# A change to a kernel

A Trainium2 kernel in raw Bass. Each change is traced through the code before it is run; then its result is given, and at the end why.

## The inputs

From the reference program:

~~~python
D_MODEL = 1024
BATCH = 1
SEQ = 256
DEPTH = 2
CHUNK = 64
EPS = 1e-6
PLE_DIM = 256
BRANCH_W = 512
N_BRANCH = 3
GLA_HEADS = 4
GLA_DK = 64
GLA_DV = 128
GLA_RANK = 16
GLA_TAU = 16.0
SB_HEADS = 8
SB_HD = 64
SB_QBLOCK = 128
SWA_QHEADS = 8
SWA_KVHEADS = 2
SWA_GROUP = SWA_QHEADS // SWA_KVHEADS
SWA_HD = 64
SWA_WINDOW = 128
SWA_NCHUNKS = SWA_WINDOW // CHUNK
REL_BUCKETS = 32
REL_MAX_DIST = 128
D_FF = 4 * D_MODEL
IN_SPLITS = (
    GLA_HEADS * GLA_DK,
    GLA_HEADS * GLA_DK,
    GLA_HEADS * GLA_DV,
    GLA_HEADS * GLA_DV,
    GLA_RANK,
    SB_HEADS * SB_HD,
    SB_HEADS * SB_HD,
    SB_HEADS * SB_HD,
    SWA_QHEADS * SWA_HD,
    SWA_KVHEADS * SWA_HD,
    SWA_KVHEADS * SWA_HD,
    N_BRANCH * D_MODEL,
)
IN_WIDTH = sum(IN_SPLITS)
kernel_name = "hybrid_gla_stickbreak_swa_block"
_drawn_inputs = setup_inputs
def setup_inputs(seed: int = 0) -> dict:
    key = jax.random.key(seed)
    ks = jax.random.split(key, 18)
    f32 = jnp.float32
    def nrm(k, shape, scale):
        return jax.random.normal(k, shape, f32) * scale
    return {
        "x": nrm(ks[0], (BATCH, SEQ, D_MODEL), 1.0),
        "p": nrm(ks[1], (DEPTH, BATCH, SEQ, PLE_DIM), 1.0),
        "norm_mix": 1.0 + nrm(ks[2], (DEPTH, D_MODEL), 0.05),
        "w_in": nrm(ks[3], (DEPTH, D_MODEL, IN_WIDTH), D_MODEL ** -0.5),
        "w_a2": nrm(ks[4], (DEPTH, GLA_RANK, GLA_HEADS * GLA_DK), GLA_RANK ** -0.5),
        "b_a": nrm(ks[5], (DEPTH, GLA_HEADS * GLA_DK), 0.1),
        "gla_norm": 1.0 + nrm(ks[6], (DEPTH, GLA_HEADS * GLA_DV), 0.05),
        "sinks": nrm(ks[7], (DEPTH, SWA_QHEADS), 1.0),
        "rel_bias": nrm(ks[8], (REL_BUCKETS, SWA_QHEADS), 0.5),
        "w_branch": nrm(ks[9], (DEPTH, N_BRANCH, BRANCH_W, D_MODEL), BRANCH_W ** -0.5),
        "w_out": nrm(ks[10], (DEPTH, D_MODEL, D_MODEL), D_MODEL ** -0.5),
        "norm_mlp": 1.0 + nrm(ks[11], (DEPTH, D_MODEL), 0.05),
        "w_up": nrm(ks[12], (DEPTH, D_MODEL, D_FF), D_MODEL ** -0.5),
        "w_down": nrm(ks[13], (DEPTH, D_FF, D_MODEL), D_FF ** -0.5),
        "norm_ple": 1.0 + nrm(ks[14], (DEPTH, D_MODEL), 0.05),
        "w_ple": nrm(ks[15], (DEPTH, PLE_DIM, D_MODEL), PLE_DIM ** -0.5),
        "w_ple_gate": nrm(ks[16], (DEPTH, D_MODEL, D_MODEL), D_MODEL ** -0.5),
        "norm_final": 1.0 + nrm(ks[17], (D_MODEL,), 0.05),
    }
def setup_inputs(seed=0):
    import zlib
    import numpy as np
    out = dict(_drawn_inputs(seed))
    spreads = {}
    factors = {'b_a': 3.446, 'gla_norm': 2.852, 'sinks': 8.0, 'norm_ple': 6.916}
    for name, (base, spread) in spreads.items():
        noise = np.random.default_rng([zlib.crc32(name.encode()), seed]).standard_normal(out[name].shape)
        drawn = base * np.exp(spread * noise) if base else spread * noise
        out[name] = __import__('jax').numpy.asarray(drawn.astype(out[name].dtype))
    for name, factor in factors.items():
        out[name] = (out[name] * factor).astype(out[name].dtype)
    return out
~~~

## The kernel

This version passes the check below. Parts that the changes do not touch are left out, as marked.

~~~python
import math
from contextlib import ExitStack
import numpy as np
import concourse.bass as bass
from concourse import mybir
F32 = mybir.dt.float32
F32R = mybir.dt.float32r
I32 = mybir.dt.int32
ALU = mybir.AluOpType
ACT = mybir.ActivationFunctionType
AX = mybir.AxisListType
P = 128
D, S, DEPTH = 1024, 256, 2
DT = D // P
RB = S // P
CHUNK, NC = 64, S // 64
EPS = 1e-6
PLE = 256
BW = 512
BT = BW // P
FF = 4 * D
FT = FF // P
REL_BUCKETS, REL_MAX = 32, 128
SPLITS = dict(qa=256, ka=256, va=512, ra=512, alr=16, qb=512, kb=512, vb=512, qc=512, kc=128, vc=128, gate=3 * D)
# ... lines 25 to 28 left out
IN_WIDTH = _c
RANK = 16
SCALE = 64 ** -0.5
TAU = 16.0
MASKED = -3e38
UNITS = []
UNIT_OF = {}
def _add(name, *units):
    UNIT_OF[name] = len(UNITS)
    UNITS.extend(units)
def _cols(matrix, sub, kt, first, width, step):
    return [(matrix, sub, 0, kt, c, step) for c in range(first, first + width, step)]
# ... lines 41 to 51 left out
_add("ple", ("w_ple", None, 0, PLE // P, 0, D))
_add("pleg", *_cols("w_ple_gate", None, DT, 0, D, 256))
U = len(UNITS)
KIND = [max((n for n in UNIT_OF if UNIT_OF[n] <= u), key=lambda n: UNIT_OF[n]) for u in range(U)]
WITHIN = [u - UNIT_OF[KIND[u]] for u in range(U)]
DOWN_K = FT // DT
ROW_MAJOR = ("va", "vb")
BY_VECTOR = ("qa", "ka", "branch0", "branch1", "branch2", "out", "up", "down", "pleg")
GROUPS = []
for _u in range(U):
    _k = KIND[_u]
    if _k == "ple" or (_k == "down" and WITHIN[_u] % DOWN_K != DOWN_K - 1):
        continue
    _e = "vector" if _k in BY_VECTOR else "scalar"
    if _k.startswith("branch"):
        GROUPS += [(_u, 2 * WITHIN[_u], _e), (_u, 2 * WITHIN[_u] + 1, _e)]
    elif _k == "down":
        GROUPS.append((_u, WITHIN[_u] // DOWN_K, _e))
    else:
        GROUPS.append((_u, WITHIN[_u], _e))
G = len(GROUPS)
ENDS = [1 + KIND[u].startswith("branch") + 3 * (KIND[u] == "ple") for u in range(U)]
DONE = [sum(ENDS[:u + 1]) for u in range(U)]
GROUPS_OF = {u: [g for g in range(G) if GROUPS[g][0] == u] for u in range(U)}
GROUP_DONE = [DONE[GROUPS[g][0]] - (g != GROUPS_OF[GROUPS[g][0]][-1]) for g in range(G)]
ORDINAL = [sum(1 for h in range(g + 1) if GROUPS[h][2] == GROUPS[g][2]) for g in range(G)]
N_FREED = {e: sum(1 for g in GROUPS if g[2] == e) for e in ("scalar", "vector")}
RAW = 3
SPLIT = 3
BANKS = 2
V_BA, V_GLA, V_MLP, V_PLE, V_MIX, V_SINK = 0, 2, 6, 14, 22, 30
NV = 38
TURNED = 30
VECTORS = ((V_BA, 2, "b_a"), (V_GLA, 4, "gla_norm"), (V_MLP, 8, "norm_mlp"), (V_PLE, 8, "norm_ple"), (V_MIX, 8, "norm_mix"))
ROUNDS = 4
TILE = 384
SPLIT_FIRST = [UNIT_OF["out"] + n for n in range(3)] + [10, 11]
WIN_LOGITS = [10, 13, 17, 21]
WIN_TURN = [12, 15, 19, 23]
WIN_OUT = [13, 16, 20, 24]
STICK_LOGITS = [14, 18, 22, 27]
STICK_BETWEEN = [16, 20, 24, 29]
STICK_OUT = [17, 21, 25, 30]
def t5_bucket(rel):
    half = REL_BUCKETS // 2
    exact = half // 2
    ret = half if rel > 0 else 0
    n = abs(rel)
    if n < exact:
        return ret + n
    large = exact + int(np.float32(np.log(np.float32(n) / np.float32(exact)))
                        / np.float32(math.log(REL_MAX / exact)) * np.float32(half - exact))
    return ret + min(large, half - 1)
WIN = 192
RELS = 320
C_ID, C_TRI, C_SB, C_GLA, C_SCAN = 0, 128, 256, 384, 512
C_KEEP = 768
C_WIN, C_HOT = 768, 768 + WIN
C_ALL = C_HOT + RELS
# ... lines 111 to 125 left out
    def __init__(self, sem, per_layer):
        self.sem, self.per_layer = sem, per_layer
    def now(self, i, n):
        return i * self.per_layer + (self.per_layer + n)
    def past(self, i, n):
        return i * self.per_layer + n
def build(nc, A, out):
    with ExitStack() as ctx:
        region = None
        def sb(name, shape, dt=F32, where=None):
            return (where or ctx).enter_context(nc.sbuf_tensor(name, shape, dt))
        def sem(name):
            return ctx.enter_context(nc.semaphore(name))
        pair = [ctx.enter_context(nc.psum_tensor(f"pair{j}", [P, 2, 512], F32)) for j in range(4)]
        M = [pair[b // 2][:, b % 2, :] for b in range(6)]
        ring = [pair[3][:, b, :] for b in range(BANKS)]
# ... lines 142 to 171 left out
        ident = const[:, C_ID:C_ID + P]
# ... lines 173 to 221 left out
        go = h[:, 0:4, :]
# ... lines 223 to 226 left out
        toep_dram = nc.dram_tensor("toeplitz", (8, RELS), F32, kind="Internal").ap()
        load_x = [sem(f"load_x{half}") for half in range(2)]
        load_ident, load_vec, load_rel, load_late, load_fin = (sem("load_" + n) for n in ("ident", "vec", "rel", "late", "fin"))
        setup_pe, setup_act, setup_dve, setup_pool = (sem(n) for n in ("setup_pe", "setup_act", "setup_dve", "setup_pool"))
# ... lines 231 to 252 left out
        sig = {n: Signal(sem(n), c) for n, c in per.items() if c}
        def freed(e, i, g, last_layer=False):
            s = sig["freed_" + GROUPS[g][2]]
            e.wait_ge(s.sem, s.past(i, ORDINAL[g]) if last_layer else s.now(i, ORDINAL[g]))
        def on(e, name, i, n):
            e.wait_ge(sig[name].sem, sig[name].now(i, n))
        def before(e, name, i, n):
            e.wait_ge(sig[name].sem, sig[name].past(i, n))
        def alone(e):
            e.sem_inc(waited, 1)
        def tick(ins, name):
            return ins.then_inc(sig[name].sem, 1)
        block = ctx.enter_context(nc.Block())
        @block.sync
        def _(sp):
# ... lines 268 to 287 left out
            s = sig["products_done"]
            sp.wait_ge(s.sem, s.past(DEPTH, DONE[UNIT_OF["ple"] - 1]))
            sp.dma_start(fin_g[:], A["norm_final"].unsqueeze(0).broadcast_to([P, D])).then_inc(load_fin, 16)
            for n in range(2 * RB):
# ... lines 292 to 297 left out
        def _(pe):
            def three(dst, hi, lo, m_hi, m_lo, start, stop):
                nc.tensor.matmul(dst, hi, m_hi, start=start, stop=False, skip_group_check=True)
                nc.tensor.matmul(dst, hi, m_lo, start=False, stop=False, skip_group_check=True)
                return nc.tensor.matmul(dst, lo, m_hi, start=False, stop=stop, skip_group_check=True)
            def mm(dst, lhsT, rhs, start=True, stop=True):
                return nc.tensor.matmul(dst, lhsT, rhs, start=start, stop=stop, skip_group_check=True)
            pe.wait_ge(load_ident, 16)
# ... lines 306 to 311 left out
            pe.wait_ge(load_vec, 16 * len(VECTORS))
            nc.tensor.transpose(M[4][:, 0:DEPTH * TURNED], vec_rows[:], ident[0:DEPTH * TURNED, 0:DEPTH * TURNED]).then_inc(setup_pe, 1)
            pe.wait_ge(load_rel, 32)
            mm(M[5][0:8, 0:RELS], rel_w[:], set_c[0:REL_BUCKETS, WIN:WIN + RELS]).then_inc(setup_pe, 1)
            with pe.Fori(0, DEPTH) as i:
                def mean_of_squares(n):
                    e = pe
                    if n == 0:
                        before(e, "sq_sum_ready", i, 6)
                        before(e, "squares", i, 12)
                    else:
                        on(e, "sq_sum_ready", i, 2 * n)
                        on(e, "squares", i, 4 * n)
                    for j, t in enumerate((sq_sum[:, 0], sq_sum[:, 1], sq[:, 0], sq[:, 1])):
                        last = mm(M[5][:, 0:S], mean_d[:], t, start=j == 0, stop=j == 3)
                    tick(last, "mean_done")
                def unit(u):
# ... lines 329 to 337 left out
                    elif kind.startswith("branch"):
                        b = int(kind[-1])
                        a_hi, a_lo = o_hi[b], o_lo[b]
                        if n == 0:
                            on(pe, f"o_lo_ready{b}", i, 1 if b == 0 else ROUNDS)
                    elif kind == "down":
                        a_hi, a_lo = u_hi, u_lo
                    elif kind == "ple":
                        a_hi, a_lo = p_hi, p_lo
                        on(pe, "p_hi_ready", i, 1)
                        on(pe, "p_lo_ready", i, 1)
                    groups = GROUPS_OF[u]
                    for j in range(w // 256):
                        if kind == "ple":
                            dst = M[j]
                        else:
                            g = groups[j] if groups else GROUPS_OF[u + DOWN_K - 1 - n % DOWN_K][0]
                            dst = ring[g % BANKS]
                            if kind != "down" or n % DOWN_K == 0:
                                if g >= BANKS:
                                    freed(pe, i, g - BANKS)
                                else:
                                    freed(pe, i, max(v for v in range(G) if v % BANKS == g), last_layer=True)
                        first = kind != "down" or n % DOWN_K == 0
                        end = kind != "down" or n % DOWN_K == DOWN_K - 1
                        for k in range(kt):
                            if j == 0 and n == 0:
                                if k % 2:
                                    pass
                                elif kind == "qa":
                                    before(pe, "x_lo_ready", i, 8 + k // 2 + 1)
                                elif kind in ("up", "pleg"):
                                    on(pe, "x_lo_ready", i, (0 if kind == "up" else 4) + k // 2 + 1)
                                elif kind == "va":
                                    on(pe, "h_lo_ready", i, k // 2 + 1)
                                elif kind == "out":
                                    on(pe, "merged_lo", i, k // 2 + 1)
                            if kind == "down" and n < DOWN_K and k % 2 == 0:
                                on(pe, "u_lo_ready", i, (n * DT + k) // 2 + 1)
                            for m in range(2):
                                st = first and k == 0 and m == 0
                                sp_ = end and k == kt - 1
                                if kind in ROW_MAJOR:
                                    break
                                c = j * 256 + m * P
                                last = three(dst[:, m * S:(m + 1) * S], hi[:, k, c:c + P], lo[:, k, c:c + P],
                                             a_hi[:, k0 + k, :], a_lo[:, k0 + k, :], st, sp_)
                            if kind in ROW_MAJOR:
                                for b in range(RB):
                                    last = three(dst[:, b * S:(b + 1) * S],
                                                 a_hi[:, k, b * P:(b + 1) * P], a_lo[:, k, b * P:(b + 1) * P],
                                                 hi[:, k, :], lo[:, k, :], k == 0 and b == 0, k == kt - 1)
                        if j < w // 256 - 1:
                            tick(last, "products_done")
                    tick(last, "products_done")
                for u in range(U):
                    if u == 1:
                        mean_of_squares(0)
                        on(pe, "alr_weights_ready", i, 1)
                        for k in range(DT):
                            last = mm(M[0][0:RANK, 0:S], w_alr[:, k, :], x[:, k, :], k == 0, k == DT - 1)
                        tick(last, "alr_done")
                    if u == UNIT_OF["up"] + 1:
                        mean_of_squares(1)
                    if u == UNIT_OF["pleg"] + 1:
                        mean_of_squares(2)
                    if u == 2:
                        on(pe, "alr_ready", i, 1)
                        for t in range(2):
                            last = mm(M[1][:, t * S:(t + 1) * S], w_a2[:, t * P:(t + 1) * P], alr[:])
                        tick(last, "decay_done")
                    if u == 5:
                        on(pe, "gla_dve", i, 8)
                        for b in range(RB):
                            for t in range(2):
                                last = nc.tensor.transpose(M[0][:, (b * 2 + t) * P:(b * 2 + t + 1) * P], k_a[:, t, b * P:(b + 1) * P], ident)
                        tick(last, "kend_turned")
                        for e in range(2):
                            for t in range(2):
                                for b in range(RB):
                                    r = slice(64 * e, 64 * e + 64)
                                    last = mm(M[2 + e][:, (t * 2 + b) * P:(t * 2 + b + 1) * P], k_dec[r, t, b * P:(b + 1) * P], q_a[r, t, b * P:(b + 1) * P])
                        tick(last, "scores_done")
                    if u == 6:
# ... lines 422 to 424 left out
                        for c in range(3):
                            r = slice(64 * (c % 2), 64 * (c % 2) + 64)
                            for t in range(2):
                                for e in range(2):
                                    at = ((c // 2) * 2 + t) * P
                                    last = mm(M[4 + c % 2][64 * e:64 * e + 64, at:at + P], k_row[r, c // 2, t, 64 * e:64 * e + 64],
                                              v_a[r, c // 2, (2 * t + e) * P:(2 * t + e + 1) * P])
                        tick(last, "dstate_done")
                    if u == 8:
                        on(pe, "gla_dve", i, 15)
                        for e in range(2):
                            for t in range(2):
                                hd = 2 * t + e
                                for b in range(RB):
                                    dst = M[2 + e]
                                    at = t * S + b * P
                                    mm(dst[:, at:at + P], v_a[:, b, hd * P:(hd + 1) * P], a_t[:, e, t, b, :], True, False)
                                    for c in range(max(2 * b, 1), 2 * b + 2):
                                        r = slice(64 * e, 64 * e + 64)
                                        last = mm(dst[:, t * S + c * CHUNK:t * S + (c + 1) * CHUNK], state[r, c - 1, t, :],
                                                  q_a[r, t, c * CHUNK:(c + 1) * CHUNK], False, c == 2 * b + 1)
                        tick(last, "gla_out_done")
# ... lines 447 to 546 left out
        def split_of(u):
            return (False, DONE[u - SPLIT]) if u >= SPLIT else (True, DONE[max(v for v in range(U) if v % SPLIT == u)])
        @block.scalar
        def _(act):
            copy = nc.scalar.activation
            act.dma_start(ident, A["constants"][:, C_ID:C_ID + P]).then_inc(load_ident, 16)
            for c0, n, name in VECTORS:
                act.dma_start(vec_rows[DEPTH * c0:DEPTH * (c0 + n), :], A[name].rearrange("l (a p) -> (l a) p", p=P)).then_inc(load_vec, 16)
            act.preload_act_table_set("natural_log_exp_and_others")
            def square(j, last_sum):
                if j >= 2:
                    act.wait_ge(sig["sq_sum_ready"].sem, last_sum)
                tick(copy(sq_sum if j == 0 else sq, x[:, 2 * j:2 * j + 2, :], ACT.Square), "squares")
            def high_of_x(j, m):
                dst, g = ((h_hi, vec[:, V_MLP:V_MLP + DT]), (h_hi, vec[:, V_PLE:V_PLE + DT]), (m_hi, g_next[:]))[m]
                for k in (2 * j, 2 * j + 1):
                    last = copy(dst[:, k, :], x[:, k, :], ACT.Copy, scale=g[:, k:k + 1])
                tick(last, "x_hi_ready")
# ... lines 565 to 568 left out
            act.wait_ge(setup_pe, 4 + 1)
            copy(vecs[:, 0:DEPTH * TURNED], M[4][:, 0:DEPTH * TURNED], ACT.Copy).then_inc(setup_act, 1)
            act.wait_ge(setup_dve, 2)
            for j in range(4):
                high_of_x(j, 2)
            square(2, sig["sq_sum_ready"].now(-1, 4 + 1))
            with act.Fori(0, DEPTH) as i:
                def split(u):
                    past, n = split_of(u)
                    s = sig["products_done"]
                    act.wait_ge(s.sem, s.past(i, n) if past else s.now(i, n))
                    r = landed[u % RAW]
                    act.wait_ge(r.sem, r.now(i, 16 * (u // RAW + 1)))
                    tick(copy(w_hi[u % SPLIT][:], raw[u % RAW][:], ACT.Copy), "hi_ready")
                def norm(n):
                    on(act, "var_ready", i, n + 1)
                    tick(copy(n_y[:], n_v[:], ACT.Ln), "root_started")
                    on(act, "root_started", i, 2 * n + 1)
                    tick(copy(n_y[:], n_y[:], ACT.Exp, scale=-0.5), "root_started")
                def high_of_h():
                    for j in range(4):
                        on(act, "h_ready", i, 2 * j + 2)
                        tick(copy(h_hi[:, 2 * j:2 * j + 2, :], h[:, 2 * j:2 * j + 2, :], ACT.Copy), "h_hi_ready")
                def empty_late(g):
                    u, n, engine = GROUPS[g]
                    kind = KIND[u]
                    f = sig["freed_vector"]
                    if kind == "branch2":
                        on(act, "merged", i, 5 + n)
                        tick(copy(m_hi[:, 2 * n:2 * n + 2, :], h[:, 2 * n:2 * n + 2, :], ACT.Copy), "merged_hi")
                    if kind == "up":
                        act.wait_ge(f.sem, f.now(i, ORDINAL[g]))
                        if n:
                            on(act, "u_lo_ready", i, n)
                        tick(copy(u_sq[:], relu[:, n % 2, :], ACT.Square), "u_sq_ready")
                        tick(copy(u_hi[:, 2 * n:2 * n + 2, :], relu[:, n % 2, :], ACT.Square), "u_hi_ready")
                    m = {"out": 0, "down": 1, "pleg": 2}.get(KIND[u])
                    if m is not None and not (m == 2 and n == 3):
                        square(n, sig["sq_sum_ready"].now(i, 2 * m + n - 1))
                def empty(g):
                    u, n, engine = GROUPS[g]
                    kind = KIND[u]
                    src = ring[g % BANKS]
                    two = src.rearrange("p (k n) -> p k n", k=2)
                    if engine == "vector":
                        f = sig["freed_vector"]
                        if kind in ("out", "down"):
                            act.wait_ge(f.sem, f.now(i, ORDINAL[g]))
                            high_of_x(n, 0 if kind == "out" else 1)
                        if kind == "pleg":
                            act.wait_ge(f.sem, f.now(i, ORDINAL[g]))
                            buf = q_b[:, 2 * (n % 2):2 * (n % 2) + 2, :]
                            tick(copy(buf, buf, ACT.Sigmoid), "ple_gate_ready")
                            on(act, "x_ready", i, n + 1)
                            high_of_x(n, 2)
                        return
                    on(act, "products_done", i, GROUP_DONE[g])
                    if kind == "kcvc":
                        for kv in range(2):
                            for half in range(2):
                                copy(k_c[64 * half:64 * half + 64, kv, :], src[64 * kv:64 * kv + 64, 0:S], ACT.Copy)
                        last = copy(v_c_t, src[:, S:2 * S], ACT.Copy)
                    else:
                        if kind.startswith("gate"):
                            b = int(kind[-1])
                            if b:
                                on(act, "freed_vector", i, ORDINAL[GROUPS_OF[UNIT_OF[f"branch{b - 1}"] + n // 2][n % 2]])
                            else:
                                on(act, "o_hi_ready0", i, 1)
                        dst = {"qa": lambda: q_a[:], "ka": lambda: k_a[:], "qb": lambda: q_b[:, 2 * n:2 * n + 2, :],
                               "kb": lambda: k_b[:, 2 * n:2 * n + 2, :], "qc": lambda: q_c[:, 2 * n:2 * n + 2, :],
                               "ra": lambda: r_t[:, 2 * n:2 * n + 2, :], "va": lambda: v_a[:, :, 256 * n:256 * n + 256],
                               "vb": lambda: v_b[:, :, 256 * n:256 * n + 256]}.get(kind, lambda: gate[:, 2 * n:2 * n + 2, :])()
                        last = copy(dst, two, ACT.Copy)
                    tick(last, "freed_scalar")
                split(0)
                split(1)
                square(3, sig["sq_sum_ready"].past(i, 6))
                act.preload_act_table_set("natural_log_exp_and_others")
                for u in range(U + 1):
                    if u == 1:
                        norm(0)
                        high_of_h()
                    if u == UNIT_OF["up"] + 1:
                        norm(1)
                    if u == UNIT_OF["pleg"] + 1:
                        split(u + 2)
                        norm(2)
                    if u and u - 1 in SPLIT_FIRST:
                        split(u + 2)
                    if u:
                        for g in GROUPS_OF[u - 1]:
                            empty(g)
                    branch_start = KIND[min(u, U - 1)].startswith("branch") and WITHIN[min(u, U - 1)] == 0
                    early = u in WIN_LOGITS or branch_start or u - 1 in SPLIT_FIRST
                    if u + 2 < U and early and u - 1 not in SPLIT_FIRST:
                        split(u + 2)
                    if u == UNIT_OF["ple"]:
                        for j in range(4):
                            on(act, "products_done", i, DONE[u] - 3 + j)
                            tick(copy(gate[:, 2 * j:2 * j + 2, :], M[j].rearrange("p (k n) -> p k n", k=2), ACT.Copy), "ple_ready")
                    if u == 2:
                        on(act, "decay_done", i, 1)
                        on(act, "vec_ready", i, 1)
                        for t in range(2):
                            tick(copy(ga[:, t, :], M[1][:, t * S:(t + 1) * S], ACT.Identity, bias=vec[:, V_BA + t:V_BA + t + 1]), "gla_act")
                        on(act, "gla_dve", i, 1)
# ... lines 676 to 685 left out
                    if u == 5:
                        on(act, "kend_turned", i, 1)
                        tick(copy(work[:, 1536:2048], M[0], ACT.Copy), "gla_act")
                    if u == 7:
                        on(act, "freed_scalar", i, ORDINAL[GROUPS_OF[UNIT_OF["ra"] + 1][0]])
                        tick(copy(r_t, r_t, ACT.Silu), "silu_ready")
                        act.preload_act_table_set("natural_log_exp_and_others")
                    if u == 8:
                        on(act, "gla_out_done", i, 1)
                        for e in range(2):
                            tick(copy(go[:, e::2, :], M[2 + e].rearrange("p (k n) -> p k n", k=2), ACT.Copy), "gla_act")
                        for e in range(2):
                            tick(copy(gc[:, e::2, :], M[2 + e].rearrange("p (k n) -> p k n", k=2), ACT.Square), "gla_act")
                    if u == 10:
                        on(act, "v_c_turned", i, 1)
                        tick(copy(v_c[:], M[2][:, 0:S].rearrange("p (b n) -> p b n", b=RB), ACT.Copy), "v_c_ready")
                        on(act, "gla_dve", i, 17)
                        tick(copy(gy, gc, ACT.Ln), "gla_act")
                        on(act, "gla_act", i, 14)
                        tick(copy(gy, gy, ACT.Exp, scale=-0.5), "gla_act")
                    if u == 12:
                        on(act, "gla_dve", i, 25)
                        tick(copy(o_hi[0], go, ACT.Copy), "o_hi_ready0")
                    if u in WIN_OUT:
                        t = WIN_OUT.index(u)
                        on(act, "win_out_done", i, t + 1)
                        tick(copy(o_hi[1][:, t, :], M[4][:, 0:S], ACT.Copy), "o_hi_ready1")
                    if u in WIN_TURN:
                        t = WIN_TURN.index(u)
                        on(act, "win_turned", i, t + 1)
                        tick(copy(win_t[:].rearrange("p e k n -> p e (k n)"), pair[0][:, :, 0:TILE], ACT.Copy), "win_act")
                    if u in WIN_LOGITS:
                        t = WIN_LOGITS.index(u)
                        on(act, "win_dve", i, 15 * t + 9)
                        for e in range(2):
# ... lines 721 to 725 left out
                    if u in STICK_OUT:
                        t = STICK_OUT.index(u)
                        on(act, "stick_out_done", i, t + 1)
                        tick(copy(o_hi[2][:, t, :], M[5][:, 0:S], ACT.Copy), "o_hi_ready2")
                    if u in STICK_LOGITS:
                        t = STICK_LOGITS.index(u)
                        on(act, "stick_logits_done", i, t + 1)
                        if t == 0:
                            on(act, "gla_dve", i, 24)
                        tick(copy(sz, pair[1][:, :, 0:TILE], ACT.Copy, scale=SCALE), "stick_act")
                        on(act, "stick_dve", i, 4 * t + 1)
                        tick(copy(sl, sl, ACT.Exp), "stick_act")
                        on(act, "stick_act", i, 4 * t + 2)
                        tick(copy(sl, sl, ACT.Ln, bias=1.0), "stick_act")
                    if u in STICK_BETWEEN:
                        t = STICK_BETWEEN.index(u)
                        on(act, "stick_dve", i, 4 * t + 4)
                        tick(copy(sl, sbeta, ACT.Exp), "stick_act")
                    if branch_start:
                        b = int(KIND[u][-1])
                        on(act, "freed_scalar", i, ORDINAL[GROUPS_OF[u - 1][0]])
                        tick(copy(gate[:], gate[:], ACT.Sigmoid), "gate_ready")
                        act.preload_act_table_set("natural_log_exp_and_others")
                    if u == UNIT_OF["out"]:
                        on(act, "p_turned", i, 1)
                        tick(copy(p_hi[:], M[0].rearrange("p (k n) -> p k n", k=2), ACT.Copy), "p_hi_ready")
                    if u + 2 < U and not early and u != UNIT_OF["pleg"] + 1:
                        split(u + 2)
                    if u:
                        for g in GROUPS_OF[u - 1]:
                            empty_late(g)
            square(3, sig["sq_sum_ready"].past(DEPTH, 6))
            act.preload_act_table_set("natural_log_exp_and_others")
            act.wait_ge(fin["dve"], 1)
            copy(y_row[:, 1, :], y_row[:, 0, :], ACT.Ln).then_inc(fin["act"], 1)
            act.wait_ge(fin["act"], 1)
            copy(y_row[:, 1, :], y_row[:, 1, :], ACT.Exp, scale=-0.5).then_inc(fin["act"], 1)
        @block.vector
        def _(dve):
            tt, ts, stt = nc.vector.tensor_tensor, nc.vector.tensor_scalar, nc.vector.scalar_tensor_tensor
            nc.vector.memset(mean_d[:], 1.0 / D)
            nc.vector.memset(mean_v[:], 1.0 / P)
            nc.vector.memset(ones[:], 1.0).then_inc(setup_dve, 1)
            nc.vector.memset(vecs[:, DEPTH * TURNED:], 1.0)
            def low_of_x(j, m):
                hi, lo, g = ((h_hi, h_lo, vec[:, V_MLP:V_MLP + DT]), (h_hi, h_lo, vec[:, V_PLE:V_PLE + DT]), (m_hi, m_lo, g_next[:]))[m]
                for k in (2 * j, 2 * j + 1):
                    last = stt(lo[:, k, :], x[:, k, :], g[:, k:k + 1], hi[:, k, :].bitcast(F32), ALU.mult, ALU.subtract)
                tick(last, "x_lo_ready")
# ... lines 775 to 781 left out
            for j in range(4):
                dve.wait_ge(sig["x_hi_ready"].sem, sig["x_hi_ready"].now(-1, 8 + j + 1))
                low_of_x(j, 2)
            with dve.Fori(0, DEPTH) as i:
                def split(u):
                    on(dve, "hi_ready", i, u + 1)
                    tick(tt(w_lo[u % SPLIT][:], raw[u % RAW][:], w_hi[u % SPLIT][:].bitcast(F32), ALU.subtract), "lo_ready")
                def norm(n):
                    on(dve, "mean_done", i, n + 1)
                    tick(ts(n_v[:], M[5][:, 0:S], EPS, None, ALU.add), "var_ready")
                    on(dve, "root_started", i, 2 * n + 2)
                    tick(stt(n_t[:], n_y[:], -0.5, n_v[:], ALU.mult, ALU.mult), "root_step")
                    on(dve, "root_step", i, 3 * n + 1)
                    tick(tt(n_t[:], n_t[:], n_y[:], ALU.mult), "root_step")
                    on(dve, "root_step", i, 3 * n + 2)
                    tick(stt(n_y[:], n_t[:], 1.5, n_y[:], ALU.add, ALU.mult), "root_step")
                    on(dve, "root_step", i, 3 * n + 3)
                def low_of_h(j):
                    two = slice(2 * j, 2 * j + 2)
                    on(dve, "h_hi_ready", i, j + 1)
                    tick(tt(h_lo[:, two, :], h[:, two, :], h_hi[:, two, :].bitcast(F32), ALU.subtract), "h_lo_ready")
                def empty(g):
                    u, n, engine = GROUPS[g]
                    kind = KIND[u]
                    src = ring[g % BANKS].rearrange("p (k n) -> p k n", k=2)
                    two = slice(2 * n, 2 * n + 2)
                    if engine == "scalar":
                        return
                    on(dve, "products_done", i, GROUP_DONE[g])
                    y2 = n_y[:].unsqueeze(1).broadcast_to([P, 2, S])
                    if kind in ("qa", "ka"):
                        tick(tt((q_a if kind == "qa" else k_a)[:], src, y2, ALU.mult), "freed_vector")
                        return
                    if kind == "up":
                        if n >= 2:
                            on(dve, "u_hi_ready", i, n - 1)
                        tick(stt(relu[:, n % 2, :].rearrange("p (k n) -> p k n", k=2), src, 0.0, y2, ALU.max, ALU.mult), "freed_vector")
                        return
                    if kind == "pleg":
                        buf = q_b[:, 2 * (n % 2):2 * (n % 2) + 2, :]
                        if n >= 2:
                            on(dve, "x_ready", i, n - 1)
                        tick(tt(buf, src, y2, ALU.mult), "freed_vector")
                        on(dve, "ple_gate_ready", i, n + 1)
                        on(dve, "ple_ready", i, n + 1)
                        tick(tt(buf, buf, gate[:, two, :], ALU.mult), "ple_mul")
                        on(dve, "ple_mul", i, n + 1)
                        tick(tt(x[:, two, :], x[:, two, :], buf, ALU.add), "x_ready")
                        on(dve, "x_hi_ready", i, 8 + n + 1)
                        low_of_x(n, 2)
                        return
                    if kind in ("out", "down"):
                        m = 0 if kind == "out" else 1
                        tick(tt(x[:, two, :], x[:, two, :], src, ALU.add), "freed_vector")
                        if u not in SPLIT_FIRST:
                            on(dve, "x_hi_ready", i, 4 * m + n + 1)
                            low_of_x(n, m)
                        return
                    b = int(kind[-1])
                    on(dve, "gate_ready", i, b + 1)
                    if b == 0:
                        tick(tt(h[:, two, :], gate[:, two, :], src, ALU.mult), "freed_vector")
                        return
                    if 4 * (b - 1) + n:
                        on(dve, "merged", i, 4 * (b - 1) + n)
                    tick(tt(gated[:].rearrange("p (k n) -> p k n", k=2), gate[:, two, :], src, ALU.mult), "freed_vector")
                    on(dve, "freed_vector", i, ORDINAL[g])
                    tick(tt(h[:, two, :], h[:, two, :], gated[:].rearrange("p (k n) -> p k n", k=2), ALU.add), "merged")
                    if b == 2 and n % 2:
                        for n in (n - 1, n):
                            two = slice(2 * n, 2 * n + 2)
                            on(dve, "merged_hi", i, n + 1)
                            tick(tt(m_lo[:, two, :], h[:, two, :], m_hi[:, two, :].bitcast(F32), ALU.subtract), "merged_lo")
                def low_of_up(n):
                    on(dve, "u_hi_ready", i, n + 1)
                    two = slice(2 * n, 2 * n + 2)
                    tick(tt(u_lo[:, two, :], u_sq[:].rearrange("p (k n) -> p k n", k=2), u_hi[:, two, :].bitcast(F32), ALU.subtract), "u_lo_ready")
                split(0)
                for c0, n, _ in VECTORS:
                    nc.vector.tensor_copy(vec[:, c0:c0 + n], vecs[:, bass.ds(i * n + DEPTH * c0, n)])
                dve.wait_ge(load_late, 16 * 3)
                nc.vector.tensor_copy(vec[:, V_SINK:], sinks[:, bass.ds(i, 1), :].rearrange("p a v -> p (a v)"))
                before(dve, "x_lo_ready", i, 12)
                tick(nc.vector.tensor_copy(g_next[:], vecs[:, bass.ds(i * DT + (DEPTH * V_MIX + DT), DT)]), "vec_ready")
                split(1)
                for u in range(U + 1):
                    if u == 0:
                        dve.wait_ge(small_landed.sem, small_landed.now(i, 32))
                        on(dve, "vec_ready", i, 1)
                        tick(tt(w_alr[:], w_alr[:], vec[:, V_MIX:V_MIX + DT].unsqueeze(2).broadcast_to([P, DT, RANK]), ALU.mult), "alr_weights_ready")
                    if u == 1:
                        norm(0)
                        on(dve, "alr_done", i, 1)
                        tick(tt(alr[:], M[0][0:RANK, 0:S], n_y[0:RANK, :], ALU.mult), "alr_ready")
                    if u == UNIT_OF["up"] + 1:
                        norm(1)
                    if u == UNIT_OF["pleg"] + 1:
                        split(u + 2)
                        norm(2)
                    if u:
                        for g in GROUPS_OF[u - 1]:
                            empty(g)
                    if u and u - 1 in SPLIT_FIRST:
                        split(u + 2)
                        if KIND[u - 1] == "out":
                            on(dve, "x_hi_ready", i, WITHIN[u - 1] + 1)
                            low_of_x(WITHIN[u - 1], 0)
                    if u == 1:
                        for k in range(DT):
                            tick(stt(h[:, k, :], x[:, k, :], vec[:, V_MIX + k:V_MIX + k + 1], n_y[:], ALU.mult, ALU.mult), "h_ready")
                            if k >= 3 and k % 2:
                                low_of_h((k - 3) // 2)
                        low_of_h(3)
# ... lines 895 to 901 left out
                            tick(nc.vector.tensor_tensor_scan(gb[:, t, :], scan_keep, ga[:, t, :], 0.0, ALU.mult, ALU.add), "gla_dve")
# ... lines 903 to 914 left out
                    if u == 4:
                        on(dve, "freed_scalar", i, ORDINAL[GROUPS_OF[UNIT_OF["va"] + 1][0]])
                        v_h = v_a.rearrange("p b (h n) -> p b h n", h=4)
                        tick(nc.vector.tensor_reduce(v_sum[:], v_h, AX.X, ALU.add), "v_centred")
# ... lines 919 to 930 left out
                        tick(nc.vector.tensor_copy(state[:, 0], M[4][:, 0:2 * P].rearrange("p (t n) -> p t n", t=2)), "gla_dve")
# ... lines 932 to 936 left out
                    if u == 10:
                        on(dve, "gla_var_done", i, 1)
                        for j in range(2):
                            tick(ts(gc[:, 2 * j:2 * j + 2, :], M[4 + j].rearrange("p (k n) -> p k n", k=2), EPS, None, ALU.add), "gla_dve")
                    if u == 11:
                        on(dve, "gla_act", i, 15)
                        on(dve, "gla_dve", i, 17)
                        tick(stt(gt, gy, -0.5, gc, ALU.mult, ALU.mult), "gla_dve")
                        on(dve, "gla_dve", i, 18)
                        tick(tt(gt, gt, gy, ALU.mult), "gla_dve")
                        on(dve, "gla_dve", i, 19)
                        tick(stt(gy, gt, 1.5, gy, ALU.add, ALU.mult), "gla_dve")
                        on(dve, "gla_dve", i, 20)
                        for a in range(4):
                            tick(stt(go[:, a, :], go[:, a, :], vec[:, V_GLA + a:V_GLA + a + 1], gy[:, a, :], ALU.mult, ALU.mult), "gla_dve")
                        on(dve, "gla_dve", i, 24)
                        on(dve, "silu_ready", i, 1)
                        tick(tt(go, go, r_t, ALU.mult), "gla_dve")
                    if u == 12:
                        on(dve, "o_hi_ready0", i, 1)
                        tick(tt(o_lo[0], go, o_hi[0].bitcast(F32), ALU.subtract), "o_lo_ready0")
                    if u in WIN_OUT:
                        t = WIN_OUT.index(u)
                        on(dve, "o_hi_ready1", i, t + 1)
                        tick(tt(o_lo[1][:, t, :], M[4][:, 0:S], o_hi[1][:, t, :].bitcast(F32), ALU.subtract), "o_lo_ready1")
                    if u in WIN_LOGITS:
                        t = WIN_LOGITS.index(u)
                        n0 = 15 * t
                        on(dve, "win_logits_done", i, t + 1)
                        on(dve, "zeroed", i, 1)
                        if t == 0:
# ... lines 968 to 972 left out
                        on(dve, "win_dve", i, n0 + 4)
                        tick(nc.vector.tensor_reduce(stat[:, 0, 0::2], win_p[:, :, 0:P], AX.X, ALU.max), "win_dve")
                        tick(nc.vector.tensor_reduce(stat[:, 0, 1::2], win_p[:, :, TILE - WIN:TILE], AX.X, ALU.max), "win_dve")
                        on(dve, "win_dve", i, n0 + 6)
                        by_head = lambda k: stat[:, k, :].rearrange("p (e b) -> p e b", e=2)
                        sink = vec[:, V_SINK + 2 * t:V_SINK + 2 * t + 2].unsqueeze(2).broadcast_to([P, 2, 2])
                        tick(tt(by_head(0), by_head(0), sink, ALU.max), "win_dve")
                        on(dve, "win_dve", i, n0 + 7)
                        tick(ts(stat[:, 1, :], stat[:, 0, :], -1.0, None, ALU.mult), "win_dve")
# ... lines 982 to 992 left out
                    if u in STICK_OUT:
                        t = STICK_OUT.index(u)
                        on(dve, "o_hi_ready2", i, t + 1)
                        tick(tt(o_lo[2][:, t, :], M[5][:, 0:S], o_hi[2][:, t, :].bitcast(F32), ALU.subtract), "o_lo_ready2")
                    if u in STICK_LOGITS:
                        t = STICK_LOGITS.index(u)
                        on(dve, "stick_act", i, 4 * t + 1)
                        tick(stt(sl, sz, -1.0, sz, ALU.mult, ALU.min), "stick_dve")
                        on(dve, "stick_act", i, 4 * t + 3)
                        tick(stt(sbeta, sz, 0.0, sl, ALU.min, ALU.subtract), "stick_dve")
                        on(dve, "stick_dve", i, 4 * t + 2)
                        tick(tt(sz, sbeta, sz, ALU.subtract), "stick_dve")
                    if u in STICK_BETWEEN:
                        t = STICK_BETWEEN.index(u)
                        on(dve, "stick_between_done", i, t + 1)
                        tick(tt(sbeta, sbeta, pair[1][:, :, 0:TILE], ALU.add), "stick_dve")
                    if u == UNIT_OF["out"]:
                        on(dve, "p_hi_ready", i, 1)
                        tick(tt(p_lo[:], M[0].rearrange("p (k n) -> p k n", k=2), p_hi[:].bitcast(F32), ALU.subtract), "p_lo_ready")
                    if u + 2 < U and u != UNIT_OF["pleg"] + 1 and u - 1 not in SPLIT_FIRST:
                        split(u + 2)
                    if u and KIND[u - 1] == "up":
                        low_of_up(WITHIN[u - 1])
            dve.wait_ge(fin["pe"], 2)
            for b in range(RB):
                last = ts(y_row[:, 0, b:b + 1], M[5 - b][:, 0:1], EPS, None, ALU.add)
            last.then_inc(fin["dve"], 1)
            dve.wait_ge(fin["act"], 2)
            stt(y_row[:, 2, :], y_row[:, 1, :], -0.5, y_row[:, 0, :], ALU.mult, ALU.mult).then_inc(fin["dve"], 1)
            dve.wait_ge(fin["dve"], 2)
            tt(y_row[:, 2, :], y_row[:, 2, :], y_row[:, 1, :], ALU.mult).then_inc(fin["dve"], 1)
            dve.wait_ge(fin["dve"], 3)
# ... lines 1025 to 1032 left out
        def _(pool):
            tt = nc.gpsimd.tensor_tensor
            def add_squares(j, n_squares):
                pool.wait_ge(sig["squares"].sem, n_squares)
                tick(tt(sq_sum, sq_sum, sq, ALU.add), "sq_sum_ready")
# ... lines 1038 to 1042 left out
            for name, s in sorted(sig.items(), key=lambda item: item[0] != "lo_ready"):
                given = {"squares": 3 + 1, "sq_sum_ready": 2, "x_ready": 4, "x_hi_ready": 4, "x_lo_ready": 4}.get(name, 0)
                if s.per_layer > given:
                    pool.sem_inc(s.sem, s.per_layer - given)
# ... lines 1047 to 1057 left out
            with pool.Fori(0, DEPTH) as i:
                before(pool, "products_done", i, DONE[UNIT_OF["ple"] - 1])
                alone(pool)
                nc.gpsimd.memset(a_t[:], 0.0)
# ... lines 1062 to 1072 left out
_INS = ["x", "p", "norm_mix", "w_in", "w_a2", "b_a", "gla_norm", "sinks", "rel_bias", "w_branch", "w_out",
        "norm_mlp", "w_up", "w_down", "norm_ple", "w_ple", "w_ple_gate", "norm_final"]
def kernel(**inputs):
# ... lines 1076 to 1083 left out
    for n, a in given.items():
        arrays["in_" + n] = a
        aps[n] = nc.dram_tensor("in_" + n, a.shape, mybir.dt.from_np(a.dtype), kind="ExternalInput").ap()
    out = nc.dram_tensor("out", (S, D), F32, kind="ExternalOutput").ap()
# ... lines 1088 to 1091 left out
~~~

## The check

Each version is built for the chip and then run in the instruction-level simulator with its race detector on. The run must end, and the outputs must be finite and agree with the reference within bounds. A version can fail by a data race, a semaphore race, a deadlock, NaN or inf, wrong values, a read of memory that it has not written, or a refusal by the build. The simulator fills memory that was never written with NaN and refuses most reads of bytes that still belong to an earlier tile. The race detector takes semaphore waits and drains, with what follows from them, as order. Queue order serves between TensorE's matmuls and transposes, except in the row-tile case below; on another engine it does not order a compute instruction's write after an earlier compute instruction's read, whatever the distance. It also counts as data races, when nothing orders them, two engines on one PSUM bank and 32-partition quadrant, reads included; two matmuls from different row tiles of one tiling mode into one bank and quadrant; and two Pool instructions in which different Q7 cores both read or both write the same 16 partitions, the cores being counted from each operand's start partition. A wait on an engine's compute instruction covers its earlier compute instructions. Most reads of SBUF or PSUM bytes last written under another tensor's name are refused, padding included.

## Change 1, to the kernel above

~~~diff
--- before.py
+++ after.py
@@ -76,6 +76,7 @@
 GROUP_DONE = [DONE[GROUPS[g][0]] - (g != GROUPS_OF[GROUPS[g][0]][-1]) for g in range(G)]
 ORDINAL = [sum(1 for h in range(g + 1) if GROUPS[h][2] == GROUPS[g][2]) for g in range(G)]
 N_FREED = {e: sum(1 for g in GROUPS if g[2] == e) for e in ("scalar", "vector")}
+WARM = 28
 RAW = 3
 SPLIT = 3
 BANKS = 2
@@ -390,6 +391,8 @@
                         if j < w // 256 - 1:
                             tick(last, "products_done")
                     tick(last, "products_done")
+                for _ in range(WARM):
+                    mm(M[4][:, 3 * P:], ident, ident)
                 for u in range(U):
                     if u == 1:
                         mean_of_squares(0)
@@ -660,6 +663,9 @@
                         for g in GROUPS_OF[u - 1]:
                             empty(g)
                     branch_start = KIND[min(u, U - 1)].startswith("branch") and WITHIN[min(u, U - 1)] == 0
+                    if u == UNIT_OF["out"]:
+                        for g in GROUPS_OF[u - 1]:
+                            empty_late(g)
                     early = u in WIN_LOGITS or branch_start or u - 1 in SPLIT_FIRST
                     if u + 2 < U and early and u - 1 not in SPLIT_FIRST:
                         split(u + 2)
@@ -703,9 +709,6 @@
                         tick(copy(gy, gc, ACT.Ln), "gla_act")
                         on(act, "gla_act", i, 14)
                         tick(copy(gy, gy, ACT.Exp, scale=-0.5), "gla_act")
-                    if u == 12:
-                        on(act, "gla_dve", i, 25)
-                        tick(copy(o_hi[0], go, ACT.Copy), "o_hi_ready0")
                     if u in WIN_OUT:
                         t = WIN_OUT.index(u)
                         on(act, "win_out_done", i, t + 1)
@@ -741,6 +744,9 @@
                         t = STICK_BETWEEN.index(u)
                         on(act, "stick_dve", i, 4 * t + 4)
                         tick(copy(sl, sbeta, ACT.Exp), "stick_act")
+                    if u == 13:
+                        on(act, "gla_dve", i, 25)
+                        tick(copy(o_hi[0], go, ACT.Copy), "o_hi_ready0")
                     if branch_start:
                         b = int(KIND[u][-1])
                         on(act, "freed_scalar", i, ORDINAL[GROUPS_OF[u - 1][0]])
@@ -751,7 +757,7 @@
                         tick(copy(p_hi[:], M[0].rearrange("p (k n) -> p k n", k=2), ACT.Copy), "p_hi_ready")
                     if u + 2 < U and not early and u != UNIT_OF["pleg"] + 1:
                         split(u + 2)
-                    if u:
+                    if u and u != UNIT_OF["out"]:
                         for g in GROUPS_OF[u - 1]:
                             empty_late(g)
             square(3, sig["sq_sum_ready"].past(DEPTH, 6))
@@ -822,13 +828,17 @@
                         if n >= 2:
                             on(dve, "x_ready", i, n - 1)
                         tick(tt(buf, src, y2, ALU.mult), "freed_vector")
+                        if n:
+                            on(dve, "x_hi_ready", i, 8 + n)
+                            low_of_x(n - 1, 2)
                         on(dve, "ple_gate_ready", i, n + 1)
                         on(dve, "ple_ready", i, n + 1)
                         tick(tt(buf, buf, gate[:, two, :], ALU.mult), "ple_mul")
                         on(dve, "ple_mul", i, n + 1)
                         tick(tt(x[:, two, :], x[:, two, :], buf, ALU.add), "x_ready")
-                        on(dve, "x_hi_ready", i, 8 + n + 1)
-                        low_of_x(n, 2)
+                        if n == 3:
+                            on(dve, "x_hi_ready", i, 8 + 4)
+                            low_of_x(3, 2)
                         return
                     if kind in ("out", "down"):
                         m = 0 if kind == "out" else 1
@@ -857,13 +867,13 @@
                     two = slice(2 * n, 2 * n + 2)
                     tick(tt(u_lo[:, two, :], u_sq[:].rearrange("p (k n) -> p k n", k=2), u_hi[:, two, :].bitcast(F32), ALU.subtract), "u_lo_ready")
                 split(0)
+                split(1)
                 for c0, n, _ in VECTORS:
                     nc.vector.tensor_copy(vec[:, c0:c0 + n], vecs[:, bass.ds(i * n + DEPTH * c0, n)])
                 dve.wait_ge(load_late, 16 * 3)
                 nc.vector.tensor_copy(vec[:, V_SINK:], sinks[:, bass.ds(i, 1), :].rearrange("p a v -> p (a v)"))
                 before(dve, "x_lo_ready", i, 12)
                 tick(nc.vector.tensor_copy(g_next[:], vecs[:, bass.ds(i * DT + (DEPTH * V_MIX + DT), DT)]), "vec_ready")
-                split(1)
                 for u in range(U + 1):
                     if u == 0:
                         dve.wait_ge(small_landed.sem, small_landed.now(i, 32))
@@ -946,13 +956,14 @@
                         tick(tt(gt, gt, gy, ALU.mult), "gla_dve")
                         on(dve, "gla_dve", i, 19)
                         tick(stt(gy, gt, 1.5, gy, ALU.add, ALU.mult), "gla_dve")
+                    if u == 12:
                         on(dve, "gla_dve", i, 20)
                         for a in range(4):
                             tick(stt(go[:, a, :], go[:, a, :], vec[:, V_GLA + a:V_GLA + a + 1], gy[:, a, :], ALU.mult, ALU.mult), "gla_dve")
                         on(dve, "gla_dve", i, 24)
                         on(dve, "silu_ready", i, 1)
                         tick(tt(go, go, r_t, ALU.mult), "gla_dve")
-                    if u == 12:
+                    if u == 14:
                         on(dve, "o_hi_ready0", i, 1)
                         tick(tt(o_lo[0], go, o_hi[0].bitcast(F32), ALU.subtract), "o_lo_ready0")
                     if u in WIN_OUT:
@@ -1009,7 +1020,9 @@
                     if u == UNIT_OF["out"]:
                         on(dve, "p_hi_ready", i, 1)
                         tick(tt(p_lo[:], M[0].rearrange("p (k n) -> p k n", k=2), p_hi[:].bitcast(F32), ALU.subtract), "p_lo_ready")
-                    if u + 2 < U and u != UNIT_OF["pleg"] + 1 and u - 1 not in SPLIT_FIRST:
+                    if u == UNIT_OF["out"]:
+                        split(u + 1)
+                    if u + 2 < U and u != UNIT_OF["pleg"] + 1 and u - 1 not in SPLIT_FIRST and u != UNIT_OF["out"] - 1:
                         split(u + 2)
                     if u and KIND[u - 1] == "up":
                         low_of_up(WITHIN[u - 1])
~~~

### Trace

**Step 1. The hunks, in order.**
- H1: new constant `WARM = 28`.
- H2: at the top of each `pe.Fori` trip, 28 × `mm(M[4][:, 3 * P:], ident, ident)`. It writes PSUM `M[4]` columns 384–511 on 128 partitions, reads `ident`, and has no wait and no tick.
- H3: ScalarE runs `empty_late` of the last branch2 unit early in `u == out` (`m_hi`, `merged`, `merged_hi`).
- H4/H5: the ScalarE copy `go → o_hi[0]` moves from u=12 to the end of u=13 (`gla_dve` 25, `o_hi_ready0`).
- H6: the late `empty_late` call is skipped at `u == out`.
- H7: for pleg, VectorE's `low_of_x(n, 2)` is delayed one group (`x_hi_ready`, `x_lo_ready`).
- H8: VectorE `split(1)` moves ahead of the `vec` copies.
- H9: the scaling of `go` moves from u=11 to 12, and `o_lo[0]` from 12 to 14.
- H10: VectorE `split(out + 1)` moves from u=out−1 to u=out (`w_lo`, `lo_ready`).

**Step 2. H2, legality and values.** `M[4] = pair[2][:, 0, :]` is one whole bank of 512 fp32. The slice `3 * P:` is [128, 128]. `ident` is [128, 128] in SBUF, so the shapes fit. Its dtype is set in left-out lines; it already serves as identity for an fp32 transpose. It is loaded before use, since `pe.wait_ge(load_ident, 16)` precedes the loop. Each matmul has `start=True` and clears the written-bits of all of `M[4]`. No printed accumulation group in `M[4]` is open at the top of a trip. The operands are legal as far as printed.

**Step 3. H2, trip i=0: who else touches the bank?** Just before the loop, TensorE issues:
- `transpose(M[4][:, 0:DEPTH * TURNED], vec_rows[:], ...).then_inc(setup_pe, 1)`, columns 0–59 on all 128 partitions;
- `pe.wait_ge(load_rel, 32)`;
- `mm(M[5][0:8, 0:RELS], ...)`.

ScalarE then does `act.wait_ge(setup_pe, 4 + 1)` and `copy(vecs[:, 0:60], M[4][:, 0:60], ACT.Copy).then_inc(setup_act, 1)`. That read covers all four quadrants of `M[4]`.

Question: does anything place the 28 new writes after or before this read?
- The read waits for `setup_pe` ≥ 5. The value 5 is met by a set-up instruction that precedes the loop, so this does not put the read after the new matmuls, which increment nothing.
- The new matmuls are the first instructions of the trip. Between the transpose and them, TensorE's only wait is `load_rel`, a DMA semaphore. The increments of `load_rel` are in left-out lines. No printed line ties them to `setup_act`.
- Lines 306–311 come before the transpose, so they cannot wait for a read of its result without deadlock.
- The lines from the transpose to `Fori` are printed without a gap. Only function definitions stand between `Fori` and the new loop.

Before the change, the first printed write to `M[4]` inside the loop was at u=6. By then TensorE had waited on `hi_ready`-dependent work and on `gla_dve`, and ScalarE's in-loop ticks follow the set-up copy. The new writes come ahead of all those waits.

Columns 384–511 are disjoint from 0–59. The Trainium skill, "PSUM — Partial Sum Buffer", states that a different address in the same bank and quadrant still collides, and that a TensorE write against a ScalarE access raises the error. The check counts this as a data race. Finding: the TensorE writes and the ScalarE read of `M[4]` are unordered in the first trip, on every schedule.

**Step 4. H2, trip i=1.** The last printed readers of `M[4]` in trip 0 are the `o_hi[1]` and `o_lo[1]` reads at u=24. TensorE waited `on(pe, "o_lo_ready1", i, ROUNDS)` before branch1, and that covers both reads. The ple unit uses `M[0..3]` only. The second trip is ordered as far as printed.

**Step 5. H3/H6.** The branch2 groups of unit out−1 have n=2 and n=3. ScalarE waits `merged` 7 and 8, copies `m_hi` and ticks `merged_hi`. VectorE at u=out runs `empty(g)` first, producing `merged` 7 and 8, then waits `merged_hi` 3 and 4. It needs `gate_ready` 3 and `products_done` of unit out−1, neither of which depends on later ScalarE work. Each group is still handled once, so the counts are unchanged and no cycle forms.

**Step 6. H10.** Let o = out. Old VectorE order: `split(o+1)` at u=o−1, `split(o+2)` at u=o. New order: both at u=o, with o+1 first, because `o − 1` is not in `SPLIT_FIRST`. The `lo_ready` ticks stay in sequence. `split(o+1)` needs `hi_ready` o+2, which ScalarE issues at u=o−1 after `products_done` of unit o−2. TensorE's unit o needs `lo_ready` of split o and `merged_lo`, both issued earlier on VectorE. Unit o+1 is delayed.

**Step 7. H8.** `split(1)` waits `hi_ready` 2. ScalarE runs `split(0)` and `split(1)` at the top of its trip, waiting only on `landed` and the past `products_done`. Neither depends on `vec_ready`, so no cycle arises. The `vec` copies now come after a later wait than before, which removes no order.

**Step 8. H7.** Ticks of `x_lo_ready` for pleg still come in the order 9, 10, 11, 12.
- n=0: no `low_of_x`.
- n=1: wait `x_hi_ready` 9, then `low_of_x(0)`.
- n=2: wait 10, then `low_of_x(1)`.
- n=3: wait 11, `low_of_x(2)`, then after the add wait 12 and `low_of_x(3)`.

ScalarE's `high_of_x(n−1, 2)` needs `x_ready` n, ticked by VectorE in group n−1. That wait chain also orders the read of `x` after VectorE's own add. `g_next` is rewritten only after `before(dve, "x_lo_ready", i, 12)`.

**Step 9. H4/H5/H9.** The `gla_dve` ticks keep their numbers: 18–20 at u=11, 21–25 at u=12. ScalarE waits 25 at u=13 and 24 at u=14. VectorE's u=12 block needs only `silu_ready` (ScalarE u=7), so both are reachable. VectorE at u=14 waits `o_hi_ready0` from ScalarE's u=13.

ScalarE's `empty` for gate0 waits `on(act, "o_hi_ready0", i, 1)`, its own tick. A gate0 unit emptied at u ≤ 13 would now hang. The unit order is in left-out lines 41–51, and the buffer aliases of `gy`, `gt`, `sz` and `gate` are in other left-out lines. This step stays open, and any fault in it lies at u ≥ 12.

**Step 10. Weighing.** The fault of step 3 is certain from printed lines. It occurs at the first instruction of the first trip, against the set-up read `copy(vecs[:, 0:60], M[4][:, 0:60])`. The open items of step 9 are possible only and would be met later. The forecast is a data race: a PSUM bank conflict on `M[4]` between the new TensorE matmuls and ScalarE's set-up copy.

Verdict before the run: it fails with a data race (chance of passing: 6 in 100).

### Result

The version failed with a data race.

~~~text
PsumBankConflict: PSUM bank conflict (core 0): Activation READ(pair2) and the earlier PE WRITE(pair2) both use PSUM bank 4, partitions 0-31, and nothing orders them: the earlier instruction is PE instruction #27 and engine Activation is only synchronized with PE instructions through #17.
Prior Instruction I-769 :  PE Matmult out=[dt.float32@pair2_set+384:[[1024, 128], [1, 128]]] in=[dt.float32@const_set:[[768, 128], [1, 128]], dt.float32@const_set:[[768, 128], [1, 128]]] start_tensor_calc=True stop_tensor_calc=True tile_size=(128, 128) tile_position=(0, 0) 
Current Instruction I-5300 : ACT Activation wait:S[setup_pe]>=5 out=[dt.float32@vecs_set:[[68, 128], [1, 60]]] in=[dt.float32@pair2_set:[[1024, 128], [1, 60]], 0, 1, 0] func=ActivationFunctionType.Copy  update:S[setup_act]++1
~~~

## Trying a fix

Step 3 found this: PE instruction #27 is a `WARM` matmul on bank 4 (`pair2+384`); Activation's `setup_pe` ≥ 5 copy into `vecs` covers PE only through #17. PE must wait for a ScalarE tick after that copy: `x_hi_ready`'s ninth count has a printed value, `setup_act`'s does not.

~~~diff
--- before.py
+++ after.py
@@ -392,4 +392,5 @@
                             tick(last, "products_done")
                     tick(last, "products_done")
+                before(pe, "x_hi_ready", i, 8 + 1)
                 for _ in range(WARM):
                     mm(M[4][:, 3 * P:], ident, ident)
~~~

Pool supplies 8 counts of `x_hi_ready`, and ScalarE's first `high_of_x(0, 2)` gives the ninth, behind the `M[4]` copy. In trip 1 the bound is the first pleg tick of trip 0. Unit 0 already waits for `x_lo_ready` 9, which follows the same tick, so no cycle should form. No count changes. The remaining risk is the unit order and the buffer aliases in left-out lines, which the moved `o_hi[0]` copy may meet. Chance of passing: 85 in 100.

The patched version passed the check.

The run confirms that the wait removes the reported conflict; the patched version was not run on a chip. The patch cures it, in the first trip holding the warm-up also behind `setup_dve` 2 and the first `high_of_x(0, 2)`, so some early overlap is given up. In the forecast, "Unit 0 already waits for `x_lo_ready` 9" guesses from left-out lines that unit 0 is `qa`. No other place shows the fault; no hunk was tested alone.

## Why change 1 failed

The deciding rule is that of the check and of the Trainium skill, "PSUM — Partial Sum Buffer": two engines must be ordered per bank and quadrant, even on disjoint columns. The same set-up transpose and copy stand in the passing kernel. There the next printed `M[4]` write came at `u == 6`, behind waits such as `alr_ready`, which follows ScalarE's in-loop work.

A chip would be harmed if the two accesses overlapped: that page reports status 1004 and mostly wrong reads, here into `vecs` (not run).

The trace in hindsight. The forecast was right. Step 3 decided it and named the accesses that the run reported.

Two phrases are false. Step 9 says "needs only `silu_ready`". That block also waits on `gla_dve` 20 and 24, which are VectorE's own ticks, so the conclusion holds. Step 1 says of H7 that `low_of_x(n, 2)` is delayed one group. That holds for n = 0 to 2, while `low_of_x(3, 2)` stays in its own group, as step 8 lists.

Step 10's "first instruction of the first trip" is not what the message names: #17 is the set-up transpose and #18 the `mm(M[5][0:8, 0:RELS], ...)`, so #27 is the ninth of the 28.

Step 3 rested on the left-out `load_rel` increments; the message confirms that no order came from them. Steps 5 and 9 rested on the left-out unit order. The patched version keeps those hunks, so step 9's gate0 hang and alias doubts produce no fault in the simulator.

To carry over. When dummy warm-up matmuls are added without waits at the top of a loop, list every other engine's access to the target PSUM bank, including set-up code before the first trip and the end of the previous trip. Unused columns of the bank give no protection. Where both engines touch the same quadrant of the bank, a semaphore wait or a drain, or what follows from them, must order the accesses.
